# A change to a kernel

A Trainium2 kernel in Tile for eight cores. Each change is traced through the code before it is run; then its result is given, and at the end why.

## The inputs

From the reference program:

~~~python
D_MODEL = 1024
BATCH = 1
SEQ = 512
DEPTH = 2
N_A = DEPTH // 2
N_B = DEPTH - N_A
N_HEADS = 16
HEAD_DIM = D_MODEL // N_HEADS
D_FF = 2816
CONV_WIDTH = 31
Q_BLOCK = 128
RMS_EPS = 1e-6
LN_EPS = 1e-5
HALF_STEP = 0.5
kernel_name = "conformer_conv_stickbreaking_yoco"
_drawn_inputs = setup_float32
def setup_float32(seed: int = 0) -> dict:
    key = jax.random.key(0)
    ks = jax.random.split(key, 32)
    f32 = jnp.float32
    def w(k, shape, fan_in):
        return jax.random.normal(k, shape, f32) * (fan_in ** -0.5)
    def gain(k, shape):
        return 1.0 + 0.02 * jax.random.normal(k, shape, f32)
    def bias(k, shape):
        return 0.01 * jax.random.normal(k, shape, f32)
    D, F = D_MODEL, D_FF
    return {
        "x": jax.random.normal(ks[0], (BATCH, SEQ, D), f32),
        "ffn1_norm": gain(ks[1], (DEPTH, D)),
        "ffn1_w_gate": w(ks[2], (DEPTH, D, F), D),
        "ffn1_w_up": w(ks[3], (DEPTH, D, F), D),
        "ffn1_w_down": w(ks[4], (DEPTH, F, D), F),
        "mix_norm": gain(ks[5], (DEPTH, D)),
        "ffn2_norm": gain(ks[6], (DEPTH, D)),
        "ffn2_w_gate": w(ks[7], (DEPTH, D, F), D),
        "ffn2_w_up": w(ks[8], (DEPTH, D, F), D),
        "ffn2_w_down": w(ks[9], (DEPTH, F, D), F),
        "conv_w_pw1": w(ks[10], (N_A, D, 2 * D), D),
        "conv_b_pw1": bias(ks[11], (N_A, 2 * D)),
        "conv_w_dw": w(ks[12], (N_A, CONV_WIDTH, D), CONV_WIDTH),
        "conv_b_dw": bias(ks[13], (N_A, D)),
        "conv_ln_g": gain(ks[14], (N_A, D)),
        "conv_ln_b": bias(ks[15], (N_A, D)),
        "conv_w_pw2": w(ks[16], (N_A, D, D), D),
        "conv_b_pw2": bias(ks[17], (N_A, D)),
        "kv_norm": gain(ks[18], (D,)),
        "w_kv": w(ks[19], (D, 2 * D), D),
        "attn_w_q": w(ks[20], (N_B, D, D), D),
        "attn_w_o": w(ks[21], (N_B, D, D), D),
        "final_norm": gain(ks[22], (D,)),
    }
def setup_float32(seed=0):
    import zlib
    import numpy as np
    out = dict(_drawn_inputs(seed))
    spreads = {}
    factors = {'ffn1_norm': 4.834,
     'mix_norm': 4.086,
     'ffn2_norm': 5.833,
     'conv_b_pw1': 23.042,
     'conv_b_dw': 17.168,
     'conv_ln_g': 15.023,
     'conv_ln_b': 28.951,
     'conv_b_pw2': 20.68,
     'kv_norm': 17.689,
     'final_norm': 7.973}
    for name, (base, spread) in spreads.items():
        noise = np.random.default_rng([zlib.crc32(name.encode()), seed]).standard_normal(out[name].shape)
        drawn = base * np.exp(spread * noise) if base else spread * noise
        out[name] = __import__('jax').numpy.asarray(drawn.astype(out[name].dtype))
    for name, factor in factors.items():
        out[name] = (out[name] * factor).astype(out[name].dtype)
    return out
def setup_inputs():
    return {k: jnp.asarray(v).astype(jnp.bfloat16) for k, v in setup_float32(0).items()}
~~~

## The kernel

This version passes the check below. Parts that the changes do not touch are left out, as marked.

~~~python
import math
from concourse import mybir
import concourse.bass as bass
from concourse.masks import make_identity
W8 = ("core_a", "core_b", "hbm")
D = 1024
F = 352
HS = 1.0 / 16
G8 = [list(range(8))]
MT = [(0, 128), (128, 128), (256, 96)]
NP = 4
T = 512 // NP
# ... lines 13 to 24 left out
OT = T // 8
# ... lines 26 to 43 left out
class Op:
    __slots__ = ("eng", "cost", "deps", "fn", "pool", "rel", "lat", "rank", "succ", "start", "end", "idx", "left", "bias", "tag", "off")
class Plan:
    def __init__(self, limits):
        self.ops, self.limits, self.tag = [], limits, None
    def add(self, eng, cost, deps, fn, pool=None, rel=(), lat=0.13, bias=0.0):
        o = Op()
        o.eng, o.cost, o.fn, o.lat, o.bias = eng, cost, fn, lat, bias
        o.rel = [r if isinstance(r, tuple) else (r, r.pool[0]) for r in rel]
        o.pool = pool.split() if pool else []
        o.deps = [d for d in deps if d is not None]
        o.succ, o.idx, o.tag = [], len(self.ops), self.tag
        self.ops.append(o)
        return o
    def order(self):
        for o in self.ops:
            for d in o.deps:
                d.succ.append(o)
        topo, left = [], {o.idx: len(o.deps) for o in self.ops}
        todo = [o for o in self.ops if not o.deps]
        while todo:
            o = todo.pop()
            topo.append(o)
            for s in o.succ:
                left[s.idx] -= 1
                if left[s.idx] == 0:
                    todo.append(s)
        for o in reversed(topo):
            o.rank = o.bias + o.cost + max([o.lat + (0.11 if s.eng == "PE" != o.eng else 0.0) + s.rank for s in o.succ], default=0.0)
            o.left = len(o.deps)
# ... lines 74 to 79 left out
        done = []
        while cand:
            best, bt = None, None
            ests = []
            for o in cand:
                e = max(ready[o.idx], free.get(o.eng, 0.0))
# ... lines 86 to 92 left out
                ests.append((e, o))
            t0 = min(e for e, _ in ests)
            best = max((x for x in ests if x[0] <= t0 + 0.12), key=lambda x: (x[1].rank + x[1].off, -x[1].idx))
            e, o = best
            o.start, o.end = e, e + o.cost
            free[o.eng] = o.end
            for p in o.pool:
                held[o.idx, p] = len(alloc[p])
                alloc[p].append(None)
            for r, p in o.rel:
                alloc[p][held[r.idx, p]] = o.end
            cand.remove(o)
            done.append(o)
            for s in o.succ:
                s.left -= 1
                if s.left == 0:
                    ready[s.idx] = max(d.end + d.lat + (0.11 if s.eng == "PE" != d.eng else 0.0) for d in s.deps)
                    cand.append(s)
        assert len(done) == len(self.ops)
        return sorted(done, key=lambda o: o.start)
def kernel(tc, ins, outs):
# ... lines 114 to 116 left out
    fp = mybir.dt.float16
# ... lines 118 to 121 left out
    dve, act, pe, pool, sp = nc.vector, nc.scalar, nc.tensor, nc.gpsimd, nc.sync
    P = Plan({"mm": 4, "st": 2, "po": 1, "att": 3})
    R = range(NP)
    with (
        tc.sbuf_pool(name="w", bufs=1) as wp,
        tc.sbuf_pool(name="sb", bufs=1) as sb,
        tc.sbuf_pool(name="at", bufs=3) as ap_,
        tc.psum_pool(name="mm", bufs=4) as pmm,
        tc.psum_pool(name="st", bufs=2) as pst,
        tc.psum_pool(name="po", bufs=1) as ppo,
        tc.psum_pool(name="hot", bufs=1) as phot,
        tc.manual_schedule(),
    ):
# ... lines 135 to 141 stand in the diff
            def go():
                last_pe[0] = fn()
            kw.setdefault("lat", 0.2)
            return P.add("PE", cost, deps, go, **kw)
        def DVE(cost, deps, fn, **kw):
            return P.add("DVE", cost, deps, fn, **kw)
        def ACT(cost, deps, fn, **kw):
            kw.setdefault("lat", 0.15)
            return P.add("ACT", cost, deps, fn, **kw)
        def POOL(cost, deps, fn, **kw):
            return P.add("POOL", cost, deps, fn, **kw)
# ... lines 153 to 156 left out
        def dc(n):
            return 0.067 + n * 0.00104
        hot = phot.tile([128, 256], f32, name="hot")
        wide = wp.tile([128, 256], bf, name="wide")
        xt = wp.tile([OT, NP, D], bf, name="xt")
        vec0 = wp.tile([16, 128], bf, name="vec0")
        vec1 = wp.tile([67, 128], bf, name="vec1")
        vec2 = wp.tile([32, 128], bf, name="vec2")
        vT0 = wp.tile([128, 16], f32, name="vT0")
        vT1 = wp.tile([128, 67], f32, name="vT1")
        vT2 = wp.tile([128, 32], f32, name="vT2")
        ident = wp.tile([128, 128], bf, name="ident")
        ident16 = wp.tile([128, 128], fp, name="ident16")
        ones = wp.tile([128, 128], bf, name="ones")
        means = wp.tile([128, 128], bf, name="means")
        epsr = {e: wp.tile([2, OT], bf, name=f"epsr{i}") for i, e in enumerate((1e-6, 1e-5))}
        mneg = wp.tile([128, 128], bf, name="mneg")
        hbg = wp.tile([128, 1], f32, name="hbg")
        junk = wp.tile([128, 1], f32, name="junk")
        xo = [wp.tile([128, 8, OT], f32, name=f"xo{q}") for q in R]
        hc = wp.tile([128, 30 + 512], fp, name="hc")
        kT = wp.tile([128, 512], fp, name="kT")
        vv = wp.tile([128, NP, 128], fp, name="vv")
        wpa = wp.tile([128, 8, 128], bf, name="wpa")
        wpg = wp.tile([128, 8, 128], bf, name="wpg")
        wp2 = wp.tile([128, 8, 128], bf, name="wp2")
        wk = wp.tile([128, 8, 128], bf, name="wk")
        wv = wp.tile([128, 8, 128], bf, name="wv")
        wq = wp.tile([128, 8, 128], bf, name="wq")
        wo = wp.tile([128, 8, 128], bf, name="wo")
        ags = [[wp.tile([128, 8, T * 8 // 8], fp, name=f"ag{q}_{i}") for i in range(3)] for q in R]
        rss = [[wp.tile([128, 8, T], fp, name=f"rs{q}_{i}") for i in range(1)] for q in R]
        a2s = [[wp.tile([128, 8, OT], fp, name=f"a2{q}_{i}") for i in range(3)] for q in R]
        fin = [wp.tile([64, 8, 256], bf, name=f"fin{q}") for q in R]
        def consts():
            dve.memset(ones[:], 1.0)
            dve.memset(means[:], -1.0 / D)
            dve.memset(wide[:], 0.0)
            for e in epsr:
                hi = bf16(D * e)
                dve.memset(epsr[e][:], D * e - hi)
                dve.memset(epsr[e][0:1, :], hi)
# ... lines 199 to 211 stand in the diff
        AFTER = {}
        FW, FL = {}, {}
        for key, n, l in (("a0", "ffn1", 0), ("b0", "ffn2", 0), ("a1", "ffn1", 1), ("b1", "ffn2", 1)):
            FW[key] = (
                FW["a0"]
                if key == "b1"
                else (
                    wp.tile([128, 8, F], bf, name=f"wg{key}"),
                    wp.tile([128, 8, F], bf, name=f"wu{key}"),
                    wp.tile([128, 3, D], bf, name=f"wd{key}"),
                )
            )
        def ffn_loads(key, n, l, after=None):
            wg, wu, wd = FW[key]
            g = ins[n + "_w_gate"][l].rearrange("(c p) f -> p c f", p=128)
# ... lines 227 to 235 stand in the diff
                load(0.39, wd[0:m, k, e : e + 512], d[o : o + m, e : e + 512], after=after)
                for k, (o, m) in enumerate(MT)
# ... lines 238 to 268 stand in the diff
            return r
        r = vload(1, 16, ins["mix_norm"].rearrange("l (c f) -> (l c) f", f=128), eng=act)
        VC["mix_norm", 0], VC["mix_norm", 1] = (vT1, r), (vT1, r + 8)
        for n in ("conv_ln_g", "conv_ln_b"):
            VC[n] = (vT1, vload(1, 8, ins[n][0].rearrange("(c f) -> c f", f=128), eng=act))
        c_bdw = vload(1, 1, ins["conv_b_dw"][:, :])
        c_bp2 = vload(1, 1, ins["conv_b_pw2"][:, :])
        c_dw = vload(1, 31, ins["conv_w_dw"][0], eng=act)
        c_pw1 = vload(
            1,
            2,
            ins["conv_b_pw1"][0].rearrange("(w r f) -> w r f", w=2, r=8)[:, bass.ds(pid, 1), :],
            dst=vec1[rows[1] : rows[1] + 2, :].unsqueeze(1),
        )
        r = vload(2, 16, ins["ffn2_norm"].rearrange("l (c f) -> (l c) f", f=128))
        VC["ffn2_norm", 0], VC["ffn2_norm", 1] = (vT2, r), (vT2, r + 8)
        for n in ("kv_norm", "final_norm"):
            VC[n] = (vT2, vload(2, 8, ins[n].rearrange("(c f) -> c f", f=128)))
        w_pw1 = ins["conv_w_pw1"][0].rearrange("(c p) f -> p c f", p=128)
        l_pa = [
            load(0.365, wpa[:, c : c + 2, :], w_pw1[:, c : c + 2, bass.ds(pid * 128, 128)], after="a0") for c in range(0, 8, 2)
        ]
        l_pg = [
            load(0.365, wpg[:, c : c + 2, :], w_pw1[:, c : c + 2, bass.ds(pid * 128 + 1024, 128)], after="a0") for c in range(0, 8, 2)
        ]
        l_p2 = [
            load(0.365, wp2[:, c : c + 2, :], ins["conv_w_pw2"][0].rearrange("(c p) f -> p c f", p=128)[:, c : c + 2, :], after="a0") for c in range(0, 8, 2)
        ]
        ffn_loads("b0", "ffn2", 0, "a0")
        w_kv = ins["w_kv"].rearrange("(c p) f -> p c f", p=128)
        l_k = [
            load(0.365, wk[:, c : c + 2, :], w_kv[:, c : c + 2, bass.ds(pid * 128, 128)], after="b0") for c in range(0, 8, 2)
        ]
        l_vw = [
            load(0.365, wv[:, c : c + 2, :], w_kv[:, c : c + 2, bass.ds(pid * 128 + 1024, 128)], after="b0") for c in range(0, 8, 2)
        ]
        ffn_loads("a1", "ffn1", 1, "b0")
        l_q = [
            load(0.365, wq[:, c : c + 2, :], ins["attn_w_q"][0].rearrange("(c p) f -> p c f", p=128)[:, c : c + 2, :], after="a1") for c in range(0, 8, 2)
        ]
        l_o = [
            load(0.365, wo[:, c : c + 2, :], ins["attn_w_o"][0].rearrange("(c p) f -> p c f", p=128)[:, c : c + 2, :], after="a1") for c in range(0, 8, 2)
        ]
# ... lines 312 to 318 stand in the diff
            lambda: pool.affine_select(
                out=mneg[:],
                in_=mneg[:],
                pattern=[[-1, 128]],
                compare_op=A.is_gt,
                fill=-1e30,
                base=0,
                channel_multiplier=1,
            ),
        )
        own = wp.tile([64, 8, OT], f32, name="own")
# ... lines 330 to 341 left out
        o_own = POOL(0.6, [o_neg], own_mask, bias=-50.0)
        def tv(vec, vT, n, key):
            def go():
                H[key] = pst.tile([128, n], bf, name="st")
                return pe.transpose(H[key][:], vec[:], ident[0:n, 0:n])
            return go
        o_t0 = PE(0.1, [o_id, l_v0], tv(vec0, vT0, 16, "v0"), pool="st")
        o_v0 = DVE(0.1, [o_t0], lambda: dve.tensor_copy(vT0[:], H["v0"][:]), rel=[o_t0])
        o_t1 = PE(0.1, [o_id] + l_v[1], tv(vec1, vT1, 67, "v1"), pool="st")
        o_t2 = PE(0.1, [o_id] + l_v[2], tv(vec2, vT2, 32, "v2"), pool="st")
# ... lines 352 to 365 stand in the diff
                ps = H["x", q] = pst.tile([128, 8, OT], bf, name="st")
                for c in range(8):
                    i = pe.transpose(ps[:, c, :], xt[:, q, c * 128 : c * 128 + 128], ident[0:OT, 0:OT])
                return i
            P.tag = ("a0", q)
            o = PE(0.4, [o_id] + l_x, tr, pool="st")
            o_x.append(DVE(0.2, [o], lambda q=q: dve.tensor_copy(xo[q][:], H["x", q][:]), rel=[o]))
        P.tag = None
        NS = 73
        rsh = [wp.tile([128, 8, T // 2], fp, name=f"rsh{i}") for i in range(2)]
        tail = (NP - 1, "b1")
# ... lines 377 to 380 left out
        ) as cc:
            sems = list(cc.sems)
            agn, rsn, a2n = [0] * NP, [0] * NP, [0] * NP
            def exchange(dst, srcf, wire, deps, **kw):
                def go():
                    s = sems.pop(0)
                    inc = cc.remote_dma_broadcast_einops(dst, srcf(), remote_sem=s, **kw)
                    cc.wait_inc(s, inc, acquire=[dst])
                o = POOL(0.06, deps, go, lat=0.35)
                return P.add("DMA", wire, [o], lambda: None, lat=0.25)
# ... lines 391 to 394 left out
            def allgather(q, srcf, deps):
                dst = ring(ags, agn, q)
                return dst, exchange(dst[:], srcf, 0.73, deps, repeat="R p f -> S p R f")
            def alltoall(q, srcf, deps):
                dst = ring(a2s, a2n, q)
                return dst, exchange(dst[:], srcf, 0.1, deps, rearrange="R p S f -> S p R f")
            def bc_t(ap):
                return ap.unsqueeze(1).to_broadcast([128, 8, OT])
            def gain(col):
                t, c = col
                return t[:, c : c + 8].unsqueeze(2).to_broadcast([128, 8, OT])
            def gdep(col):
                return o_v0 if col[0] is vT0 else o_v1 if col[0] is vT1 else o_v2
            def q_of(key):
                return key[-1]
            def colsum(srcf, deps, key, eps=None, broad=True):
                def go():
                    ps = H[key] = pst.tile([128, OT], f32, name="st")
                    src = srcf()
                    if eps is not None:
                        pe.matmul(ps[:], lhsT=ones[0:2, :], rhs=epsr[eps][:], start=True, stop=False)
                    for c in range(8):
                        i = pe.matmul(
                            ps[:], lhsT=ones[:], rhs=src[:, c, :], start=(c == 0 and eps is None), stop=(c == 7)
                        )
                    return i
                def wide_go():
                    ps = H[key, "w"] = pst.tile([128, 8, OT], f32, name="st")
                    w = ones if eps is not None else means
                    i = pe.matmul(ps[:], lhsT=w[:], rhs=srcf()[:], start=True, stop=(eps is None))
                    if eps is not None:
                        i = pe.matmul(ps[:, 0, :], lhsT=ones[0:2, :], rhs=epsr[eps][:], start=False, stop=True)
                    return i
                def add():
                    H[key] = sb.tile([128, OT], f32, name=f"sum{q_of(key)}")
                    dve.tensor_reduce(
                        H[key][:], H[key, "w"][:].rearrange("p c t -> p t c"), mybir.AxisListType.X, A.add
                    )
                if not broad:
                    return PE(0.3, deps + [o_c], go, pool="st")
                o = PE(0.18, deps + [o_c], wide_go, pool="st")
                return DVE(dc(T), [o], add, rel=[o])
            def rsqrt(key, o, q, n=128, w=OT):
                z = f"{q}" if w == OT else f"{q}n"
                def a():
                    H["y0", z] = sb.tile([n, w], f32, name=f"y0{z}")
                    dve.tensor_scalar(
                        H["y0", z][:].bitcast(i32), H[key][:].bitcast(i32), -0.5, float(RMAGIC), A.mult, A.add
# ... lines 443 to 446 left out
                def c():
                    dve.tensor_tensor(H["yt", z][:], H["yt", z][:], H[key][:], A.mult)
# ... lines 449 to 451 left out
                def e():
                    t = H[key + "y"] = sb.tile([n, w], f32, name=f"yy{z}")
                    dve.scalar_tensor_tensor(t[:], H["yb", z][:], RC0, H["y0", z][:], A.add, A.mult)
                p = o
                for i, f in enumerate((a, b, c, d, e)):
                    p = DVE(0.1 if w == OT else 0.07, [p], f, rel=[o] if i == 2 and o.pool else ())
                return p
            RK = RC2 * 32.0
            def rstd(q, o_xo, tag):
                def go():
                    H["sq", q] = sb.tile([128, 8, OT], bf, name=f"sq{q}")
                    act.activation(H["sq", q][:], xo[q][:], AF.Square)
                o = ACT(0.2, [o_xo], go)
                o = colsum(lambda: H["sq", q], [o], tag, 1e-6, broad=tag[0] not in "af")
                return rsqrt(tag, o, q)
            def scaled(q, tag, col, o_xo, o_y, dt=fp, nm="u"):
                def g():
                    H["xg", nm, q] = sb.tile([128, 8, OT], f32, name=f"xg{nm}{q}")
                    pool.tensor_tensor(H["xg", nm, q][:], xo[q][:], gain(col), A.mult)
                og = POOL(0.36, [o_xo, gdep(col)], g)
                def go():
                    xg, y = H["xg", nm, q], bc_t(H[tag + "y"][:])
                    H[nm, q] = sb.tile([128, 8, OT], dt, name=f"{nm}{q}")
                    dve.scalar_tensor_tensor(H[nm, q][:], xg[:], RK, y, A.mult, A.mult)
                o = DVE(dc(T), [og, o_y], go)
                return o
            def flat(t):
                return t[:].rearrange("p c t -> p (c t)")
            def norm_gather(q, col, o_xo, tag):
                oy = rstd(q, o_xo, tag)
                ou = scaled(q, tag, col, o_xo, oy)
                dst, o = allgather(q, lambda: flat(H["u", q]), [ou])
# ... lines 484 to 490 stand in the diff
                def s1():
                    act.activation(sj[:, 0, :], x0[:, 0:half], AF.Square, accum_out=ss[:, 0:1])
                def s2():
                    y = x0[:, half:D]
                    dve.tensor_tensor_reduce(sj[:, 1, :], y, y, 1.0, D * 1e-6, A.mult, A.add, accum_out=ss[:, 1:2])
                def s3():
# ... lines 497 to 502 stand in the diff
                o = DVE(0.16, [o, o_id], lambda: dve.tensor_scalar(ydg[:], ident[:], H["x0y"][:], RK, A.mult, A.mult))
                res = []
                for h in range(2):
                    def mm(h=h):
                        ps = H["xn", h] = pmm.tile([128, 4, T], f32, name="mm")
                        for c in range(4):
                            k = 4 * h + c
                            i = pe.matmul(ps[:, c, :], lhsT=x0[:, k * 128 : k * 128 + 128], rhs=ydg[:], start=True, stop=True)
                        return i
                    om = PE(pec(T, 4), [o], mm, pool="mm")
                    vt, c0 = col
                    def ev1(h=h):
                        for c in range(2):
                            act.activation(
                                dst[:, 4 * h + c, :], H["xn", h][:, c, :], AF.Copy, scale=vt[:, c0 + 4 * h + c : c0 + 4 * h + c + 1]
                            )
# ... lines 519 to 531 stand in the diff
                for k, (o, m) in enumerate(MT):
                    def mm(half, w, k=k, o=o, m=m):
                        def go():
                            if half == 0:
                                H["gu", q, k] = pmm.tile([128, 2, T], f32, name="mm")
                            ps = H["gu", q, k]
                            for c in range(8):
                                i = pe.matmul(
                                    ps[0:m, half, :],
                                    lhsT=w[:, c, o : o + m],
                                    rhs=u[:, :, c, :],
                                    start=(c == 0),
                                    stop=(c == 7),
                                )
                            return i
                        return go
                    o_g = PE(pec(T, 8), [o_u, o_p] + og, mm(0, wg), pool="mm", lat=0.2)
                    o_p = PE(pec(T, 8), [o_u, o_g] + ou, mm(1, wu), lat=0.2)
# ... lines 550 to 558 stand in the diff
                    def silu(k=k, m=m):
                        H["sg", q, k] = sb.tile([128, T], f32, name=f"sg{q}{k % 2}")
                        act.activation(H["sg", q, k][0:m, :], H["gu", q, k][0:m, 0, :], AF.Silu)
                    def mul(k=k, m=m):
                        if k == 0:
                            H["hT", q] = sb.tile([128, 3, T], fp, name=f"hT{q}")
                        dve.scalar_tensor_tensor(
                            H["hT", q][0:m, k, :],
# ... lines 567 to 572 left out
                    o_s = ACT(ac(T), [o_g, o_p], silu)
                    o_h.append(DVE(dc(T), [o_s, o_p] + o_h[-1:], mul, rel=[o_g]))
                ev = []
                for jp in range(2):
# ... lines 577 to 589 left out
                    o_d = PE(pec(T, 12), o_h + od, down, pool="mm", lat=0.2)
                    def evac(eng, lo, hi, jp=jp):
                        def go():
                            if (q, key) == tail:
                                if ("snh", jp) not in H:
                                    H["snh", jp] = sb.tile([128, 8, 4, OT], fp, name=f"snh{jp}")
                                dst = H["snh", jp][:, :, lo:hi, :].rearrange("p s j t -> p j s t")
                                src = H["dn", q, jp][:, lo:hi, :].rearrange("p j (s t) -> p j s t", s=8)
                                if eng is act:
                                    act.activation(dst, src, AF.Copy)
                                else:
                                    dve.tensor_copy(dst, src)
                                return
                            if ("snd", q, key) not in H:
                                H["snd", q, key] = sb.tile([128, 8, 8, OT], fp, name=f"send{q}")
                            dst = H["snd", q, key][:, :, 4 * jp + lo : 4 * jp + hi, :].rearrange("p s j t -> p j s t")
                            src = H["dn", q, jp][:, lo:hi, :].rearrange("p j (s t) -> p j s t", s=8)
                            if eng is act:
                                act.activation(dst, src, AF.Copy)
                            else:
                                dve.tensor_copy(dst, src)
                        return go
                    if jp == 0 and (q, key) != tail:
                        ev.append(ACT(ac(4 * T), [o_d], evac(act, 0, 4), rel=[o_d]))
                    else:
                        e0 = ACT(ac(2 * T), [o_d], evac(act, 0, 2))
                        ev += [e0, DVE(dc(2 * T), [o_d, e0], evac(dve, 2, 4), rel=[o_d])]
                        e0 = ev[-1]
                        e0.deps.remove(ev[-2])
                if (q, key) == tail:
                    return tail_sum(q, ev)
                rb = ring(rss, rsn, q)
                o_rs = exchange(
                    rb[:],
                    lambda: H["snd", q, key][:].rearrange("p s j t -> p s (j t)"),
# ... lines 625 to 628 left out
                def f1():
                    H["l1", q] = sb.tile([128, 4, T], fp, name=f"l1{q}")
                    dve.tensor_tensor(H["l1", q][:], rb[:, 0:4, :], rb[:, 4:8, :], A.add)
                def f2():
                    H["l2", q] = sb.tile([128, 2, T], fp, name=f"l2{q}")
                    dve.tensor_tensor(H["l2", q][:], H["l1", q][:, 0:2, :], H["l1", q][:, 2:4, :], A.add)
                def f3(i):
                    def go():
                        xf = flat(xo[q])
                        dve.scalar_tensor_tensor(xf, H["l2", q][:, i, :], 0.5 / HS, xf, A.mult, A.add)
# ... lines 639 to 645 stand in the diff
                for h in range(2):
                    o = exchange(
                        rsh[h][:],
                        lambda h=h: H["snh", h][:].rearrange("p s j t -> p s (j t)"),
                        0.37,
                        ev[2 * h : 2 * h + 2],
                        rearrange="R p S f -> S p R f",
                    )
# ... lines 654 to 659 left out
                    def add(h=h):
                        xh = xo[q][:, 4 * h : 4 * h + 4, :].rearrange("p c t -> p (c t)")
                        dve.scalar_tensor_tensor(xh, H["ts", h][:], 0.5 / HS, xh, A.mult, A.add)
                    res.append(DVE(dc(T // 2), [o], add, rel=[o]))
                done = DVE(0.0, res, lambda: None, lat=0.127)
                return done
# ... lines 666 to 670 left out
            def conv(q, o_xo):
                u, o_u = norm_gather(q, VC["mix_norm", 0], o_xo, f"m{q}")
# ... lines 673 to 677 left out
                o_g = PE(pec(T, 8), [o_u] + l_pg, pa, pool="mm", lat=0.2)
                o_a = PE(pec(T, 8), [o_g] + l_pa, pb, lat=0.2)
                def g1():
                    H["cg", q] = sb.tile([128, T], f32, name=f"sg{q}0")
                    act.activation(H["cg", q][:], H["cv", q][:, 1, :], AF.Tanh, bias=hbg[:], scale=0.5)
                def g2():
                    dve.tensor_scalar(H["cg", q][:], H["cg", q][:], 0.5, 0.5, A.mult, A.add)
                def g3():
                    dve.scalar_tensor_tensor(
# ... lines 687 to 690 left out
                        A.add,
# ... lines 692 to 694 left out
                o = DVE(0.15, [o], g2)
                o = DVE(0.27, [o, o_a, o_v1], g3, rel=[o_g])
                o_hc.append(o)
                def dw():
                    ps = H["dw", q] = pmm.tile([128, T], f32, name="mm")
                    for k in range(31):
                        i = pe.matmul(
                            ps[:],
                            lhsT=diag[:, k, :],
# ... lines 704 to 708 left out
                o_d = PE(pec(T, 31), o_hc[-2:] + o_dg, dw, pool="mm", lat=0.2)
                def ev():
                    H["cs", q] = sb.tile([128, T], fp, name=f"cs{q}")
                    act.activation(H["cs", q][:], H["dw", q][:], AF.Identity, bias=vT1[:, c_bdw : c_bdw + 1])
                o = ACT(0.25, [o_d], ev, rel=[o_d])
                P.tag = ("ln", q)
                cr, o_cr = alltoall(q, lambda: H["cs", q][:].rearrange("p (s t) -> p s t", s=8), [o])
                o_mu = colsum(lambda: cr, [o_cr], f"mu{q}")
                def l2():
                    H["xc", q] = sb.tile([128, 8, OT], f32, name=f"xc{q}")
                    dve.tensor_tensor(H["xc", q][:], cr[:], bc_t(H[f"mu{q}"][:]), A.add)
# ... lines 720 to 725 left out
                o_xc = DVE(dc(T), [o_mu, o_cr], l2)
# ... lines 727 to 734 left out
                def l6():
                    dve.tensor_tensor(H["xl", q][:], H["xl", q][:], gain(VC["conv_ln_b"]), A.add)
                def l7():
                    H["ca", q] = sb.tile([128, 8, OT], fp, name=f"ca{q}")
                    act.activation(H["ca", q][:], H["xl", q][:], AF.Silu)
                o = DVE(dc(T), [o_y, o_xl], l5)
                o = DVE(dc(T), [o], l6)
# ... lines 742 to 745 left out
            def out_proj(q, w, rhs, deps, o_xo, bias):
# ... lines 747 to 758 left out
                def add():
                    dve.tensor_tensor(xo[q][:], xo[q][:], d[:], A.add)
                return DVE(dc(T), [o, o_xo], add)
            o_kt, o_vv = [], []
            def kv(q, u, o_u):
# ... lines 764 to 770 left out
                o1 = ACT(ac(T), [o_k, o_v], lambda: act.activation(kT[:, T * q : T * q + T], H["kv", q][:, 0, :], AF.Copy))
# ... lines 772 to 781 left out
            def attention(q, o_xo):
                u, o_u = norm_gather(q, VC["mix_norm", 1], o_xo, f"n{q}")
# ... lines 784 to 794 left out
                for e in range(2):
# ... lines 796 to 802 left out
                    o_z = PE(pec(n, 1) + 0.07, [o_q, o_neg] + o_kt[: q + 1], mz, pool="mm att", lat=0.2)
# ... lines 804 to 806 left out
                    def omb(e=e):
                        t = H["th", q, e]
                        pool.tensor_scalar(t[:, 0:n], t[:, 0:n], -0.5, 0.5, A.mult, A.add)
                    def scan(e=e):
                        c = H["P", q, e] = ap_.tile([128, 513], f32, name="P")
# ... lines 812 to 814 left out
                    def sub(e=e):
                        c = H["P", q, e]
                        t = H["wt", q, e] = ap_.tile([128, 512], fp, name="wt")
                        dve.tensor_tensor(t[:, 0:n], c[:, 1 : n + 1], c[:, 0:n], A.subtract)
                    o = ACT(ac(n), [o_z], th, rel=[o_z])
                    o = POOL(0.06 + n * 0.00103, [o], omb)
                    o = DVE(0.06 + n * 0.0021, [o], scan)
                    o = DVE(dc(n), [o], sub)
                    def tr(e=e):
                        pt = H["pt", q, e] = pmm.tile([128, 512], fp, name="mm")
# ... lines 825 to 829 left out
                    o_r = PE(pec(T, nb), [o], tr, pool="mm", lat=0.2)
                    def cp(e=e):
                        t = H["wT", q, e] = ap_.tile([128, 512], fp, name="wT")
                        act.activation(t[:, 0:n], H["pt", q, e][:, 0:n], AF.Copy)
                    o = ACT(ac(n), [o_r], cp, rel=[o_r])
# ... lines 835 to 846 left out
                    o_po.append(
                        PE(pec(T, nb), [o] + o_vv[: q + 1] + o_po, mo, pool="po" if e == 0 else None, rel=[(o_z, "att")], lat=0.2)
                    )
                P.tag = ("wo", q)
                def ev():
                    H["os", q] = sb.tile([128, T], fp, name=f"os{q}")
                    act.activation(H["os", q][:], H["po", q][:], AF.Copy)
                o = ACT(ac(T), o_po, ev, rel=[o_po[0]])
                d, o = allgather(q, lambda: H["os", q][:], [o])
                return out_proj(q, wo, lambda c: d[:, c, :], [o] + l_o, o_xo, None)
            def finish(q, o_xo):
# ... lines 858 to 861 left out
                def sums():
                    H["f", q] = pst.tile([64, 128], f32, name="st")
                    return pe.matmul(H["f", q][:], lhsT=ones[:, 0:64], rhs=flat(H["sq", q]), start=True, stop=True)
                def pick():
                    H[f"f{q}"] = sb.tile([64, 1], f32, name=f"fsum{q}")
                    H["fj", q] = sb.tile([64, 128], f32, name="fj")
                    dve.tensor_tensor_reduce(
                        H["fj", q][:], H["f", q][:], flat(own), 1.0, D * 1e-6, A.mult, A.add, accum_out=H[f"f{q}"][:]
                    )
                def g(i):
                    def go():
                        if i == 0:
                            H["uf", q] = sb.tile([128, 2, OT, 4], bf, name=f"uf{q}")
                        ga = vt[:, c0 + i : c0 + 8 : 2].unsqueeze(2).to_broadcast([128, 4, OT])
                        dve.tensor_tensor(
                            H["uf", q][:, i].rearrange("p t c -> p c t"), xo[q][:, i::2, :], ga, A.mult
                        )
                    return go
                def tr():
                    ps = H["ft", q] = pst.tile([64, 2, 128], bf, name="st")
# ... lines 882 to 885 left out
                o_g = DVE(0.14, [o_xo, o_v2], g(0))
                o_g = DVE(0.14, [o_g], g(1))
                o = PE(0.18, [o, o_c], sums, pool="st")
                o = DVE(dc(128), [o, o_own], pick, rel=[o])
                o_y = rsqrt(f"f{q}", o, q, n=64, w=1)
                o_t = PE(0.4, [o_g, o_id], tr, pool="st")
# ... lines 892 to 896 left out
                o = DVE(0.33, [o_t, o_y], cp, rel=[o_t])
                o = exchange(fin[q][:], lambda: H["fs", q][:], 0.73, [o], repeat="R p f -> S p R f")
                dst = outs[0][0, T * q : T * q + T, :].rearrange("(r t) (c e) -> (t c) r e", r=8, c=4)
                P.add("DMA", 0.73, [o], lambda: sp.dma_start(out=dst, in_=fin[q][:]), lat=2.0)
            st = list(o_x)
            for q in R:
                P.tag = ("a0", q)
                if q == 0:
# ... lines 905 to 911 stand in the diff
            for q in R:
                P.tag = ("b0", q)
                u, o_u = norm_gather(q, VC["ffn2_norm", 0], st[q], f"b{q}")
                st[q] = ffn(q, "b0", u, o_u)
            for q in R:
                P.tag = ("a1", q)
                oy = rstd(q, st[q], f"c{q}")
                ou = scaled(q, f"c{q}", VC["ffn1_norm", 1], st[q], oy)
                d1, o1 = allgather(q, lambda q=q: flat(H["u", q]), [ou])
                ou = scaled(q, f"c{q}", VC["kv_norm"], st[q], oy, nm="uk")
                d2, o2 = allgather(q, lambda q=q: flat(H["uk", q]), [ou])
                P.tag = ("kv", q)
                kv(q, d2[:].rearrange("p r (c t) -> p r c t", c=8), o2)
                P.tag = ("a1", q)
                st[q] = ffn(q, "a1", d1[:].rearrange("p r (c t) -> p r c t", c=8), o1)
            for q in R:
                P.tag = ("att", q)
                st[q] = attention(q, st[q])
            for q in R:
                P.tag = ("b1", q)
                u, o_u = norm_gather(q, VC["ffn2_norm", 1], st[q], f"d{q}")
                st[q] = ffn(q, "b1", u, o_u)
            for q in R:
                P.tag = ("fin", q)
                finish(q, st[q])
            t = 0.0
# ... lines 938 to 944 stand in the diff
                    for _ in range(n):
                        pe.matmul(hot[:], lhsT=ones[:], rhs=wide[:], start=True, stop=True)
                    t = o.end
                o.fn()
            print('PLAN', max(o.end + (0 if o.succ else o.lat) for o in P.ops))
~~~

## The check

Each version is built for the chip and then run in the instruction-level simulator with its race detector on. The run must end, and the outputs must be finite and agree with the reference within bounds. A version can fail by a data race, a semaphore race, a deadlock, NaN or inf, wrong values, a read of memory that it has not written, or a refusal by the build. The simulator fills memory that was never written with NaN and refuses most reads of bytes that still belong to an earlier tile. Tile gives a tile its slot at its first write; tiles of one tag take their slots in the order in which the code first writes them, while other ready work may be reordered; a deadlock over slots is found when the kernel is built.

## Change 1, to the kernel above

~~~diff
--- before.py
+++ after.py
@@ -135,7 +135,6 @@
         diag = wp.tile([128, 31, 128], bf, name="diag")
         x0 = diag[:, 8:16, :].rearrange("p k f -> p (k f)")
         sp.dma_start(out=x0[:], in_=ins["x"][0, 0:T, :])
-        pid = sp.partition_id()
         last_pe = [None]
         H = {}
         def PE(cost, deps, fn, **kw):
@@ -199,13 +198,15 @@
             dve.memset(hc[:, 0:30], 0.0)
             dve.memset(mneg[:], 0.0)
         o_c = DVE(0.5, [], consts)
-        def load(cost, dst, src, eng=None, paced=True, lat=1.7, deps=(), after=None):
+        def load(cost, dst, src, eng=None, paced=True, lat=1.7, deps=(), after=None, now=False):
             def go():
                 dma = (eng or sp).dma_start(out=dst, in_=src)
                 if paced and last_pe[0] is not None:
                     tc.add_manual_dep(dma.ins, last_pe[0].ins.name, SYNC, reason="pace weight loads")
             if not after:
-                return P.add("DMA", cost, deps, go, lat=lat)
+                if now:
+                    go()
+                return P.add("DMA", cost, deps, (lambda: None) if now else go, lat=lat, bias=500.0 if now else 0.0)
             o = P.add("SPQ", 2.2 * cost, deps, go)
             AFTER.setdefault(after, []).append(o)
             return P.add("DMA", cost, [o], lambda: None, lat=lat)
@@ -227,9 +228,9 @@
             u = ins[n + "_w_up"][l].rearrange("(c p) f -> p c f", p=128)
             d = ins[n + "_w_down"][l]
             n = 1 if after else 2
-            og = [load(0.27 * n, wg[:, c : c + n, :], g[:, c : c + n, :], after=after) for c in range(0, 8, n)]
+            og = [load(0.27 * n, wg[:, c : c + n, :], g[:, c : c + n, :], after=after, now=not after, lat=1.7 if after else 2.4) for c in range(0, 8, n)]
             ou = [
-                load(0.27 * n, wu[:, c : c + n, :], u[:, c : c + n, :], after=after)
+                load(0.27 * n, wu[:, c : c + n, :], u[:, c : c + n, :], after=after, now=not after, lat=1.7 if after else 2.4)
                 for c in range(0, 8, n)
             ]
             od = [
@@ -238,31 +239,30 @@
                 for e in (0, 512)
             ]
             FL[key] = (og, ou, od)
-        l_x0 = P.add("DMA", 0.73, [], lambda: None, lat=1.9)
-        l_x = []
-        l_x.append(
-            load(
-                0.9,
-                xt[:].unsqueeze(2),
-                ins["x"][0].rearrange("(q r t) e -> t q r e", q=NP, r=8)[:, :, bass.ds(pid, 1), :],
-                paced=False,
-                lat=2.6,
-            )
-        )
+        l_x0 = P.add("DMA", 0.76, [], lambda: None, lat=2.4, bias=900.0)
         v0_src = ins["ffn1_norm"].rearrange("l (c f) -> (l c) f", f=128)
-        l_v0 = P.add("ACT", 0.4, [], lambda: act.dma_start(out=vec0[:], in_=v0_src), bias=300.0)
-        l_v0 = P.add("DMA", 0.03, [l_v0], lambda: None, lat=2.0)
+        def first_loads():
+            act.dma_start(out=vec0[:], in_=v0_src)
+            act.activation(junk[:], ones[:, 0:1], AF.Silu)
+            src = ins["x"][0].rearrange("(q r t) e -> t q r e", q=NP, r=8)[:, :, bass.ds(act.partition_id(), 1), :]
+            act.dma_start(out=xt[:].unsqueeze(2), in_=src)
+        o_tab = ACT(1.8, [o_c], first_loads, bias=300.0)
+        l_v0 = P.add("DMA", 0.03, [o_tab], lambda: None, lat=0.5)
         ffn_loads("a0", "ffn1", 0)
+        pid = sp.partition_id()
+        l_x = [P.add("DMA", 0.37, [o_tab], lambda: None, lat=2.5, bias=300.0)]
         VC = {("ffn1_norm", 0): (vT0, 0), ("ffn1_norm", 1): (vT0, 8)}
         l_v = {1: [], 2: []}
         rows = {1: 0, 2: 0}
         vecs = {1: (vec1, vT1), 2: (vec2, vT2)}
+        L_AQ = []
         def vload(i, n, src, dst=None, eng=None):
             r = rows[i]
             rows[i] += n
             dst = vecs[i][0][r : r + n, :] if dst is None else dst
             if eng is act:
-                o = P.add("ACT", 0.4, [], lambda: act.dma_start(out=dst, in_=src), bias=50.0)
+                o = P.add("ACT", 0.55, [o_tab], lambda: act.dma_start(out=dst, in_=src))
+                L_AQ.append(o)
                 l_v[i].append(P.add("DMA", 0.03, [o], lambda: None, lat=2.0))
             else:
                 l_v[i].append(load(0.45, dst, src, paced=(i == 2), lat=2.0))
@@ -312,7 +312,6 @@
         ffn_loads("b1", "ffn2", 1, "a1")
         o_id = POOL(0.7, [], lambda: make_identity(nc, ident[:]))
         o_i16 = DVE(0.1, [o_id], lambda: dve.tensor_copy(ident16[:], ident[:]))
-        o_tab = ACT(1.4, [o_c], lambda: act.activation(junk[:], ones[:, 0:1], AF.Silu), bias=100.0)
         o_neg = POOL(
             0.3,
             [o_c],
@@ -352,14 +351,12 @@
         o_v2 = DVE(0.1, [o_t2], lambda: dve.tensor_copy(vT2[:], H["v2"][:]), rel=[o_t2])
         o_v1 = DVE(0.2, [o_t1], lambda: dve.tensor_copy(vT1[:], H["v1"][:]), rel=[o_t1])
         o_hb = DVE(0.07, [o_v1], lambda: dve.tensor_scalar(hbg[:], vT1[:, c_pw1 + 1 : c_pw1 + 2], 0.5, None, A.mult))
-        o_dg, L_DG = [], []
+        o_dg = []
         for k in range(31):
             def go(k=k):
                 eng.tensor_scalar(diag[:, k, :], ident[:], vT1[:, c_dw + k : c_dw + k + 1], None, A.mult)
             eng = dve
             o_dg.append(DVE(0.16, [o_v1, o_id], go))
-            if 16 <= k < 24:
-                L_DG.append(o_dg[-1])
         o_x = []
         for q in R:
             def tr(q=q):
@@ -484,7 +481,7 @@
                 return dst[:].rearrange("p r (c t) -> p r c t", c=8), o
             def local_norm(col):
                 half = D // 2
-                dst = diag[:, 16:24, :].bitcast(fp)
+                dst = wp.tile([128, 8, T], fp, name="u0")
                 ss = wp.tile([128, 2], f32, name="ss")
                 sj = diag[:, 0:8, :].rearrange("p (h k) f -> p h (k f)", h=2)
                 ydg = wp.tile([128, 128], fp, name="ydg")
@@ -497,6 +494,8 @@
                     H["x0"] = sb.tile([128, 1], f32, name="s0")
                     dve.tensor_tensor(H["x0"][:], ss[:, 0:1], ss[:, 1:2], A.add)
                 o1 = ACT(ac(half) + 0.1, [l_x0, o_tab], s1)
+                for w in L_AQ:
+                    w.deps.append(o1)
                 o2 = DVE(dc(half), [l_x0], s2)
                 o = DVE(0.07, [o1, o2], s3)
                 o = rsqrt("x0", o, 0, w=1)
@@ -519,13 +518,13 @@
                     def ev2(h=h):
                         g = vt[:, c0 + 4 * h + 2 : c0 + 4 * h + 4].unsqueeze(2).to_broadcast([128, 2, T])
                         dve.tensor_tensor(dst[:, 4 * h + 2 : 4 * h + 4, :], H["xn", h][:, 2:4, :], g, A.mult)
-                    oa = ACT(0.36, [om, gdep(col)], ev1)
-                    ob = DVE(dc(2 * T), [om, gdep(col), oa], ev2, rel=[om])
+                    oa = ACT(0.5, [om, gdep(col)], ev1, bias=150.0)
+                    ob = DVE(dc(2 * T), [om, gdep(col), oa], ev2, rel=[om], bias=150.0)
                     ob.deps.remove(oa)
                     res += [oa, ob]
                 done = DVE(0.0, res, lambda: None, lat=0.0)
-                return dst.rearrange("p c (r t) -> p r c t", r=8), done
-            def ffn(q, key, u, o_u):
+                return dst[:].rearrange("p c (r t) -> p r c t", r=8), done
+            def ffn(q, key, u, o_u, o_res=None):
                 wg, wu, wd = FW[key]
                 og, ou, od = FL[key]
                 o_h, o_p = [], None
@@ -550,9 +549,6 @@
                     if key == "a0" and q == 0 and k == 0:
                         o_t1.deps.append(o_p)
                         for w in l_v[2]:
-                            w.deps.append(o_p)
-                    if key == "a0" and q == 0 and k == 2:
-                        for w in L_DG:
                             w.deps.append(o_p)
                     for w in AFTER.pop(key, ()):
                         w.deps.append(o_p)
@@ -639,7 +635,7 @@
                     return go
                 o = DVE(0.33, [o_rs], f1)
                 o = DVE(0.2, [o], f2)
-                o = DVE(dc(T), [o], f3(0))
+                o = DVE(dc(T), [o, o_res], f3(0))
                 return DVE(dc(T), [o], f3(1))
             def tail_sum(q, ev):
                 res = []
@@ -905,7 +901,7 @@
                     u, o_u = local_norm(VC["ffn1_norm", 0])
                 else:
                     u, o_u = norm_gather(q, VC["ffn1_norm", 0], st[q], f"a{q}")
-                st[q] = ffn(q, "a0", u, o_u)
+                st[q] = ffn(q, "a0", u, o_u, st[q])
             for q in R:
                 P.tag = ("conv", q)
                 st[q] = conv(q, st[q])
@@ -938,7 +934,7 @@
             for o in P.order():
                 if o.eng == "PE":
                     gap = o.start - max(t, 1.0)
-                    if t < 5.5:
+                    if t < 6.8:
                         n = int(gap / 0.215)
                     else:
                         n = int((gap - 0.15) * 0.7 / 0.131)
~~~

### Trace

**Step 1. Hunks in order.**
- 135: `pid = sp.partition_id()` leaves the top of the kernel.
- 199: `load` gains `now`, which calls `go()` while the plan is being built.
- 227: the a0 gate and up loads use `now`; buffers `wga0`, `wua0`.
- 238: `l_x` and `l_v0` become timing ops behind `first_loads` on ACT, which writes `vec0`, `junk`, `xt`; `pid` returns after `ffn_loads("a0")`; ACT vector loads depend on `o_tab` and enter `L_AQ`.
- 312: the old `o_tab` goes.
- 352, 550: `L_DG` and its waits go.
- 484: `dst` becomes tile `u0`, [128, 8, 128] fp16.
- 497: each `L_AQ` op waits for `o1`.
- 519: costs and biases; `dst[:]`; `ffn` takes `o_res`.
- 639, 905: `f3(0)` waits for `o_res`, given for a0 only.
- 938: a warm-up threshold on `hot`.

**Step 2. Is `pid` used before its new place, or on another engine?** The printed uses are `c_pw1`, `wpa`, `wpg`, `wk` and `wv`, all after `ffn_loads("a0", ...)`. Each goes through `load` with `eng=None`, so `(eng or sp)` issues it on SP, the engine that read the register. The `xt` load moved to ACT takes its own `act.partition_id()`. Lines 153 to 156 and 330 to 341 are left out; the latter stand after the definition.

**Step 3. Early loads.** For a0, `after=None`, so n = 2 and c = 0, 2, 4, 6: four gate DMAs and four up DMAs, covering chunks 0 to 7. `go()` runs with `last_pe[0]` still None, so no pacing edge is made. The returned op has `lambda: None`, so the DMA is not repeated. The readers, `lhsT=w[:, c, o : o + m]`, are emitted in the final loop, later than these writes, so the tracked read-after-write carries the semaphore. The tile `wga0` is shared with b1, whose load has `after="a1"` and therefore goes through `AFTER`; its write follows the a0 matmuls in emission. `od` does not use `now` and is still emitted by its planned op.

**Step 4. Is anything in `first_loads` read before it is written?** The call reads `ones[:, 0:1]`; `o_tab` has dep `[o_c]`, and `consts` runs `dve.memset(ones[:], 1.0)` at cost 0.5, so it sorts earlier. `vec0` is read by `o_t0` with deps `[o_id, l_v0]`, and `l_v0` depends on `o_tab`, cost 1.8. `xt` is read by the transposes with deps `[o_id] + l_x`, where `l_x` is one op behind `o_tab`. The destination is [16, 4, 1, 1024], matching source order t, q, r, e with r cut to one. ACT may issue a plain DMA: the Trainium skill's DMA page puts SP and ACT on the hardware descriptor path. The latencies 0.5 and 2.5 are only estimates; completion comes from the tracked semaphore.

**Step 5. Names and cycles.** `o_tab` is now defined before `vload`, and `ACT`, `o_c`, `junk` and `xt` all precede it. `L_AQ` is filled by the three kinds of vector load with `eng=act`: `mix_norm`, two layer-norm vectors, `c_dw`; that is four ops. Then `w.deps.append(o1)` runs when `local_norm` is called, before `P.order()`. `o1` needs `l_x0` and `o_tab` only. `l_x0` has no deps, and `o_tab` needs `o_c`. So `L_AQ` → `l_v[1]` → `o_t1` → `o_v1` never leads back to `o1`. The local norm's gain uses `gdep(col)` = `o_v0`, through `vec0`, not `vec1`. `o_t1` also waits for the k = 0 `o_p`, which needs `o_u`; none of its inputs comes from `vT1`. No cycle.

**Step 6. Does removing `L_DG` expose `diag`?** Formerly slices 16 to 23 held u. Now u has its own bytes, so those slices have no earlier user. Slices 8 to 15 still hold `x0`, and 0 to 7 hold `sj`. Their overwriters, `o_dg` for k = 0, 8, 15, depend on `o_v1` ← `o_t1` ← `o_p` of a0, q = 0, k = 0 ← `o_u` ← both `om` products and their evacuations. So every read of `x0` and write of `sj` is emitted before the first diagonal write. In the 550 hunk the surviving `w.deps.append(o_p)` belongs to `for w in l_v[2]`, so that loop still has its body.

**Step 7. `u0`.** ACT writes chunks 4h+0 and 4h+1, DVE writes 4h+2 and 4h+3; h = 0, 1 fill all 8. `dst[:].rearrange("p c (r t) -> p r c t", r=8)` gives [128, 8, 8, 16], and `u[:, :, c, :]` gives 128 columns for a [m, 128] output. The activation pool also names a tile `u0` in `scaled` at q = 0, but that is `sb`, while this one is `wp`; slots are shared within a pool's tag. The growth is 8·128·2 = 2048 bytes per partition, and the total cannot be formed because several `sb` tiles are left out. A rough sum of the printed tiles stays below the Trainium skill's 208 KiB usable on its SBUF page, though not by a wide margin.

**Step 8. PSUM in the local norm.** `xn` is [128, 4, 128] fp32, 2048 bytes, one bank. ACT reads columns 0 and 1, DVE reads 2 and 3. The PSUM page says two readers of one bank collide, reads included; these two accesses lie in one tracked tile, so same-bank pairs are serialised in emission order.
`ob` releases `om` while `ob.deps.remove(oa)` leaves `oa` free to be planned later. Could another `mm` tile take that slot before `oa` is emitted? Two `xn` tiles leave two of four slots. The q = 0 gate matmul needs `o_u`, which joins both `oa` and both `ob`. The q = 1 gate needs the later `xt` load, a norm and a gather. With bias 150 on `oa`, a fifth tile ahead of it is implausible. The same pattern in the ffn evacuation is untouched, yet its planned times shift, so a small slot-deadlock risk remains.

**Step 9. Residual.** For q = 0 the local norm does not read `xo[0]`, so nothing formerly ordered `o_x[0]` before `f3(0)` reads and writes `xf`. With `xt` loaded later, that order matters more. `f3(0)` now has deps `[o, o_res]`, with `o_res = st[q]` evaluated before reassignment, hence `o_x[q]`. Other calls pass None, which `add` filters by `if d is not None`. `f3(1)` follows `f3(0)`.

**Step 10. Warm-up matmuls.** They read `ones` and `wide` and write `hot`, which nothing printed reads. Every early PE op lies behind `o_tab` or, for q = 0, `o1`, so `consts` has been emitted. A negative `n` gives an empty range.

**Step 11. Weighing.** No certain fault was met. The riskiest new access is the in-place residual on `xo[0]` after the later `xt` load, closed by `o = DVE(dc(T), [o, o_res], f3(0))`. What remains is a possible slot order from the shifted plan (deadlock) and, below it, the 2 KiB of space. The forecast is that the version will pass.

Verdict before the run: it passes the check (chance of passing: 82 in 100).

### Result

The version passed the check.

## Why change 1 passed

A near version read memory that it had not written, or went out of bounds:

~~~text
concourse.bass_interp.WorkerFailure: Worker process crashed during simulation: 2 (exit code 1), 3 (exit code 1), 5 (exit code 1), 6 (exit code 1), 7 (exit code 1)
Worker 2 raised RuntimeError: Attempt to read data for sbuf tensor xo0_137 (id: 24) accessed memory that's uninitialized
(The other workers' errors are in this exception's `raised`, and on stderr.)
~~~

From that version to this one:

~~~diff
--- before.py
+++ after.py
@@ -525,5 +525,5 @@
                 done = DVE(0.0, res, lambda: None, lat=0.0)
                 return dst[:].rearrange("p c (r t) -> p r c t", r=8), done
-            def ffn(q, key, u, o_u):
+            def ffn(q, key, u, o_u, o_res=None):
                 wg, wu, wd = FW[key]
                 og, ou, od = FL[key]
@@ -636,5 +636,5 @@
                 o = DVE(0.33, [o_rs], f1)
                 o = DVE(0.2, [o], f2)
-                o = DVE(dc(T), [o], f3(0))
+                o = DVE(dc(T), [o, o_res], f3(0))
                 return DVE(dc(T), [o], f3(1))
             def tail_sum(q, ev):
@@ -902,5 +902,5 @@
                 else:
                     u, o_u = norm_gather(q, VC["ffn1_norm", 0], st[q], f"a{q}")
-                st[q] = ffn(q, "a0", u, o_u)
+                st[q] = ffn(q, "a0", u, o_u, st[q])
             for q in R:
                 P.tag = ("conv", q)
~~~

The easiest place to break is the first residual add on `xo[0]`. `f3` reads and rewrites it: `scalar_tensor_tensor(xf, H["l2", q][:, i, :], 0.5 / HS, xf, A.mult, A.add)`. The bytes come only from the copies kept in `o_x`.

For q = 0 the branch takes `local_norm(...)`, which reads `x0` and never `xo[0]`. Without `o_res`, `st[0]` is then overwritten by the result of `ffn`, so `o_x[0]` has no successor in the plan. Its rank is only its cost, and the scheduler may emit it after `f3(0)`. For q = 1, 2, 3, `norm_gather` already depends on `st[q]`.

In the near version five workers crashed, and the one error shown, from worker 2, reports "sbuf tensor xo0_137 ... uninitialized". The message does not name the reader, but in the printed plan every other reader of `xo[0]` comes after `f3(0)`, so `f3(0)` is the first to read it. The lines that differ give it `[o, o_res]` and pass `st[q]`, so the copy is emitted first and the tracked dependency supplies the wait.

The kernel before this change had no such edge either. There the `xt` load had no plan dependency, so the copy likely found an early idle place; that was only planned time. The change put the load behind `o_tab`, hence `o_c`.

The deciding rule comes from the code (the operations are emitted in planned order) and the message.

On a chip. No chip run of this version is shown, and a pass in the simulator leaves that open.

The trace in hindsight. Step 9 decided it: `xo[0]` has no reader in the local norm, and `o_res` is what orders the copy before `f3(0)`. Step 6 names only k = 0, 8, 15 as overwriters: the diagonal writes for all of k = 0 to 15 land on `sj` and `x0`, and all have the same dependency on `o_v1`. The counts agree: four `L_AQ` operations, 2048 bytes for `u0`, 2048 bytes for an `xn` bank.

Step 9 did not say that the copy, lacking successors, also gets a rank of only its own cost, which is why the planner could leave it late. The pass settles the two open doubts for this build: no slot deadlock in `mm`, and space for `u0`. Step 7's rough space sum covered only the printed tiles, and step 8's "implausible" was a guess about planned times.

To carry over. When a load is moved later in a hand-ordered plan, check that every in-place update of the loaded data has a plan dependency on the copy that fills it, especially on a special-case branch that skips the usual reader.
